# A change to a kernel

A Trainium2 kernel in raw Bass. Each change is traced through the code before it is run; then its result is given, and at the end why.

## The inputs

From the reference program:

~~~python
D_MODEL = 2048
BATCH = 1
SEQ = 256
DEPTH = 1
GRID_W = 64
N_META = 16
EPS = 1e-6
NEG_INF = -1e30
NA_HEADS = 8
NA_HEAD_DIM = 128
NA_WIN_ROWS = 8
NA_WIN_COLS = 16
NA_COL_BLOCK = 16
NA_KEY_COLS = NA_COL_BLOCK + NA_WIN_COLS
MLA_HEADS = 8
MLA_Q_RANK = 512
MLA_KV_RANK = 256
MLA_NOPE_DIM = 128
MLA_ROPE_DIM = 64
MLA_V_DIM = 128
MLA_QK_DIM = MLA_NOPE_DIM + MLA_ROPE_DIM
ROPE_THETA = 10000.0
Q_BLOCK = 128
D_FF = 5632
CONV_W = 3
NA_WIDTH = NA_HEADS * NA_HEAD_DIM
MLA_WIDTH = MLA_HEADS * MLA_V_DIM
D_MIX = NA_WIDTH + MLA_WIDTH
IN_COLS = 3 * NA_WIDTH + MLA_Q_RANK + MLA_KV_RANK + MLA_ROPE_DIM
IN_SPLITS = [NA_WIDTH, 2 * NA_WIDTH, 3 * NA_WIDTH, 3 * NA_WIDTH + MLA_Q_RANK, 3 * NA_WIDTH + MLA_Q_RANK + MLA_KV_RANK]
HEAD_DIM = 128
MOBA_HEADS = 8
MOBA_BLOCK = 256
MOBA_TOPK = 3
MOBA_Q_CHUNK = 32
SB_HEADS = 8
SB_Q_BLOCK = 128
POOL_WINDOWS = (2, 4, 8, 16)
POOL_GROUPS = len(POOL_WINDOWS)
POOL_GROUP = 256
POOL_WIDTH = POOL_GROUP * POOL_GROUPS
N_BRANCH = 3
def setup_inputs(seed=0):
    out = dict(first_inputs(seed))
    for name, value in second_inputs(seed + 1).items():
        if name != "x":
            out[name + "_2"] = value
    return out
def setup_inputs(seed=0):
    import zlib
    import numpy as np
    out = dict(_drawn_inputs(seed))
    spreads = {}
    factors = {'conv_b': 8.0,
     'norm_mix_2': 6.208,
     'norm_ffn_2': 17.829,
     'pool_scale_2': 8.0,
     'norm_final_2': 7.919,
     'rel_bias_2': 4.884}
    for name, (base, spread) in spreads.items():
        noise = np.random.default_rng([zlib.crc32(name.encode()), seed]).standard_normal(out[name].shape)
        drawn = base * np.exp(spread * noise) if base else spread * noise
        out[name] = __import__('jax').numpy.asarray(drawn.astype(out[name].dtype))
    for name, factor in factors.items():
        out[name] = (out[name] * factor).astype(out[name].dtype)
    return out
~~~

## The kernel

This version passes the check below. Parts that the changes do not touch are left out, as marked.

~~~python
from contextlib import ExitStack
import numpy as np
import concourse.bass as bass
from concourse import mybir
F32 = mybir.dt.float32
F32R = mybir.dt.float32r
ACT = mybir.ActivationFunctionType
ALU = mybir.AluOpType
AX_X = mybir.AxisListType.X
P = 128
D = 2048
DB = D // P
META = 16
SEQ = 256
L = META + SEQ
Q0 = META - 2
NQ = L - Q0
QT = 3
QR = NQ // QT
KR = -(-L // 3)
KR2 = L - 2 * KR
LN_EXP = "natural_log_exp_and_others"
HEADS = 8
EPS = 1e-6
NEG = -1e30
FF = 5632
FFB = FF // P
GRID = 64
ROWS = SEQ // GRID
RPR, RPW = 15, 2 * GRID - 1
ROPE = 64
CQB, CKVB = 4, 2
MLA_QK = 192
WINDOWS = (2, 4, 8, 16)
DISTS = 2 * SEQ - 1
BUCKETS = 32
GC = 512
CE = 1024
RING = 4
AHEAD = 2
CD = DB // 2
CF = FFB // 2
CH = HEADS // 2
VEC_SIZES = dict(mix_g=DB, ffn_g=DB, conv_w=3 * FFB, conv_b=FFB, cq_g=CQB, ckv_g=CKVB, na_q_g=1,
                 na_k_g=1, q_nope_g=1, q_rope_g=1, k_nope_g=1, k_rope_g=1, out_g=DB, mix2_g=DB,
                 ffn2_g=DB, final_g=DB, pool_scale=HEADS)
VEC = {name: sum(list(VEC_SIZES.values())[:i]) for i, name in enumerate(VEC_SIZES)}
NVEC = sum(VEC_SIZES.values())
class At:
    def __init__(self, n=0, g=0):
        self.n, self.g = n, g
    def past(self, chunks, groups):
        return At(self.n + chunks, self.g + groups)
class Turn:
    def __init__(self, at, i, chunks, groups):
        assert chunks % RING == 0
        self.first, self.i, self.chunks, self.groups = at, i, chunks, groups
def chunks_behind(at, j=0):
    return at.n + j if isinstance(at, At) else at.i * at.chunks + (at.first.n + j)
def groups_behind(at, per, j=0):
    return at.g * per + j if isinstance(at, At) else at.i * (at.groups * per) + (at.first.g * per + j)
def shifted(at, chunks, groups):
    if isinstance(at, At):
        return at.past(chunks, groups)
    return Turn(at.first.past(chunks, groups), at.i, at.chunks, at.groups)
def slot_of(at, j):
    return (at.n + j if isinstance(at, At) else at.first.n + j) % RING
def loads_of_slot(at, j):
    if isinstance(at, At):
        return (at.n + j) // RING + 1
    return at.i * (at.chunks // RING) + ((at.first.n + j) // RING + 1)
def build(nc, hT, wts, vecs, ident, ones, tril, triu, rot, cos_sin, rp, meta_b, na_mask, relT, onehot,
          neg, inv_count, out):
    NCH = wts.shape[0]
    dist_dram = nc.dram_tensor("distances", (P, HEADS, DISTS + 1), F32, kind="Internal").ap()
    with ExitStack() as ctx:
        def sb(name, shape, dt=F32):
            return ctx.enter_context(nc.sbuf_tensor(name, shape, dt))
        def sem(name):
            return ctx.enter_context(nc.semaphore(name))
# ... lines 81 to 87 left out
        ident_s = sb("ident_s", [P, P])
        ones_s = sb("ones_s", [P, P])
        rstd = sb("rstd", [P, L])
        rs_a = sb("rs_a", [P, L])
        rs_b = sb("rs_b", [P, L])
        ss = sb("ss", [P, L])
        small = sb("small", [P, 4, 3])
        quads = sb("quads", [P, 2, 4, L])
        quad_a, quad_b = quads[:, 0], quads[:, 1]
        eps_s = sb("eps_s", [P, 1])
        rot_s = sb("rot_s", [ROPE, ROPE])
        tab = sb("tab", [ROPE, 4, L])
        BIG = 90496
        arena = (nc.sbuf_usable_end - BIG) // 32 * 32
        assert nc.sbuf_base <= arena
        def at(name, offset, shape, dt=F32):
            return nc.alloc_sbuf_tensor_at(name, shape, dt, offset=arena + offset)
# ... lines 105 to 116 left out
        sq2 = at("sq2", T0, [P, 2, L])
# ... lines 118 to 121 left out
        vc = at("vc", T0 + 6528, [P, L])
        vt = at("vt", T0 + 7616, [P, 3, P])
        sx = at("sx", T0 + 9152, [P, 3, L])
        pt = at("pt", T0 + 12416, [P, 3, NQ])
        sqr = at("sqr", T0 + 12416, [ROPE, L])
        qg = at("qg", T0 + 13504, [ROPE, L])
# ... lines 128 to 157 left out
        SBN = 3 * P
# ... lines 159 to 173 left out
        acc = ctx.enter_context(nc.psum_tensor("acc", [P, 4, 512], F32))
        aux = ctx.enter_context(nc.psum_tensor("aux", [P, 4, 512], F32))
        cos_s, sin_s, kpe, kpe_sq = (tab[:, k, :] for k in range(4))
        kpe_g = quad_b[0:ROPE, 3, :]
# ... lines 178 to 182 left out
        vec_landed, consts_landed, eps_ready = sem("vec_landed"), sem("consts_landed"), sem("eps_ready")
        h_landed = [sem(f"h_landed{q}") for q in range(4)]
        xh_ready = sem("xh_ready")
        sq_ready, sq_used = sem("sq_ready"), sem("sq_used")
        x_ready = sem("x_ready")
        ss_ready, ss_sum, rs_ready = sem("ss_ready"), sem("ss_sum"), sem("rs_ready")
        lat_hi, lat_ready, lat_sum, lat_rs = sem("lat_hi"), sem("lat_ready"), sem("lat_sum"), sem("lat_rs")
        kpe_rot = sem("kpe_rot")
        silu_in, silu_out = sem("silu_in"), sem("silu_out")
        act_hi, act_ready = sem("act_hi"), sem("act_ready")
        bias_landed, bias_masked, bias_free = sem("bias_landed"), sem("bias_masked"), sem("bias_free")
        dist_landed, dist_sum, dist_ready, dist_stored = (
            sem("dist_landed"), sem("dist_sum"), sem("dist_ready"), sem("dist_stored"))
        mask_landed, tables_landed = sem("mask_landed"), sem("tables_landed")
        pool_step, pool_ready = sem("pool_step"), sem("pool_ready")
        yb_hi, gate_out = sem("yb_hi"), sem("gate_out")
        m_sum, m_hi, m_ready = sem("m_sum"), sem("m_hi"), sem("m_ready")
        hg_ready, out_ready, stored = sem("hg_ready"), sem("out_ready"), sem("stored")
        STEPS = ("sqn", "sq", "sqa", "vc", "sums", "rot", "rs", "qk", "vtp", "vt", "scores", "sx", "exp", "p", "pt", "ptc", "ptd", "pv", "out", "done")
        S = {k: {s: sem(f"{k}_{s}") for s in STEPS} for k in ("na", "mla", "moba")}
        SB = {s: sem(f"sb_{s}") for s in ("copy", "z", "v", "zs", "ln", "sp", "cum", "u", "exp", "a", "pv", "out", "done")}
        class Att:
            def __init__(self, kind, rows, tiles, keys, key_rows, scale, sx, pt, vt, osq, small, ss):
                self.sx, self.pt, self.vt, self.osq, self.small, self.ss = sx, pt, vt, osq, small, ss
                self.kind, self.rows, self.tiles, self.keys, self.scale = kind, rows, tiles, keys, scale
                self.nq = rows * tiles
                self.kt = [(k // key_rows, k, min(key_rows, keys - k)) for k in range(0, keys, key_rows)]
                self.s = S[kind]
        NA = Att("na", QR, QT, L, KR, float(P) ** -0.5, sx_na, pt_na, vt_na, osq_na, small_na, ss_na)
        MLA = Att("mla", QR, QT, L, KR, float(MLA_QK) ** -0.5, sx, pt, vt, osq, small, ss)
        MOBA = Att("moba", P, SEQ // P, SEQ, P, float(P) ** -0.5, sx, pt, vt, osq, small, ss)
        AT_CQ = At()
        AT_CKV = AT_CQ.past(CD, 1)
        AT_QUP = AT_CKV.past(CD, 1)
        AT_KVUP = AT_QUP.past(6, 4)
        AT_QKV = AT_KVUP.past(4, 4)
        AT_OUTB = AT_QKV.past(6 * CD, 6)
        AT_OUTA = AT_OUTB.past(4 * CH, 4)
        AT_FFN = AT_OUTA.past(4 * CH, 4)
        AT_DOWN = AT_FFN.past(11 * 2 * CD, 22)
        AT_IN2 = AT_DOWN.past(4 * CF, 4)
        AT_IN2S = AT_IN2.past(6 * CD, 6)
        AT_MERGEA = AT_IN2S.past(8 * CD, 8)
        AT_POOL = AT_MERGEA.past(4 * (CD + CH), 8)
        AT_MERGE = AT_POOL.past(2, 2)
        AT_OUT2 = AT_MERGE.past(4 * 2 * (CD + CH), 16)
        AT_FFN2 = AT_OUT2.past(4 * CD, 4)
        AT_DOWN2 = AT_FFN2.past(11 * 2 * CD, 22)
        AT_END = AT_DOWN2.past(4 * CF, 4)
        assert nc.sbuf_base <= arena
        assert AT_END.n + RING == NCH
        NCONST = 4 * 16
        NA_DMAS = 7
        def flat(ap):
            return ap.rearrange("p e n -> p (e n)")
        block = ctx.enter_context(nc.Block())
        @block.sync
        def _(sp):
            def load(n, slot):
                sp.dma_start(raw[:, slot, :], wts[bass.ds(n, 1)].rearrange("c p f -> p (c f)"))\
                    .then_inc(raw_landed[slot], 16)
            sp.dma_start(vec[:], vecs).then_inc(vec_landed, 16)
            def load_h(q):
                sp.dma_start(h[:, 4 * q:4 * q + 4, :], hT[:, 4 * q:4 * q + 4, :]).then_inc(h_landed[q], 16)
            load_h(0)
            load(0, 0)
            sp.wait_ge(h_landed[0], 16)
            load(1, 1)
            load_h(1)
            load(2, 2)
            sp.wait_ge(h_landed[1], 16)
            load_h(2)
            load(3, 3)
            load_h(3)
            for dst, src in ((ones_s[:], ones), (ident_s[:], ident), (tab[:, 0:2, :], cos_sin), (rot_s[:], rot)):
                sp.dma_start(dst, src).then_inc(consts_landed, 16)
            with sp.Fori(1, NCH // RING) as i:
                for s in range(RING):
                    sp.wait_ge(lo_ready, i * RING + (s + 1 - RING))
                    load(i * RING + s, s)
            for q in range(4):
# ... lines 264 to 267 left out
        def _(pool):
            pool.dma_start(onehot_s[:], onehot).then_inc(dist_landed, 16)
            pool.dma_start(neg_s[:], neg).then_inc(dist_landed, 16)
            pool.dma_start(relT_s[:], relT).then_inc(dist_landed, 16)
            pool.dma_start(triu_s[:], triu).then_inc(tables_landed, 16)
            pool.dma_start(invc[:], inv_count).then_inc(tables_landed, 16)
            pool.wait_ge(dist_ready, 1)
            pool.dma_start(dist_dram.rearrange("c h d -> h c d"), dist.unsqueeze(1).to_broadcast([HEADS, P, DISTS + 1]))\
                .then_inc(dist_stored, 16)
            pool.wait_ge(chunk_used, AT_QKV.n)
            pool.dma_start(mask_s[0:QR], na_mask).then_inc(mask_landed, 16)
            pool.memset(bias[:], 0.0).then_inc(bias_free, 1)
            pool.wait_ge(mask_landed, 16)
            with pool.Fori(0, HEADS) as i:
# ... lines 282 to 284 left out
                for r in range(ROWS):
                    a = 0
                    while a < GRID:
# ... lines 288 to 291 left out
                        dst = bias[q % QR:q % QR + n, q // QR, META:L].rearrange("p (r c) -> p r c", c=GRID)
                        pool.dma_start(dst, src).then_inc(bias_landed, 16)
                        a += n
                pool.wait_ge(bias_landed, i * (16 * NA_DMAS) + 16 * NA_DMAS)
                pool.tensor_tensor(bias[0:QR], bias[0:QR], mask_s[0:QR], ALU.add).then_inc(bias_masked, 1)
            pool.wait_ge(dist_stored, 16)
            pool.wait_ge(chunk_used, AT_IN2.n + 1)
            with pool.Fori(0, HEADS) as i:
                pool.wait_ge(bias_free, i + (HEADS + 1))
                for t in range(2):
                    pool.dma_start(bias2[:, t, :],
                                   bass.AP(dist_dram.tensor, i * (DISTS + 1) + (SEQ - 1 - t * P),
                                           [[HEADS * (DISTS + 1) - 1, P], [1, SEQ]])).then_inc(bias_landed, 16)
            pool.wait_ge(MOBA.s["done"], HEADS + 1)
            pool.dma_start(tril_s[:], tril).then_inc(tables_landed, 16)
            pool.wait_ge(bank_free, 4 + 4 * AT_MERGEA.g)
            pool.wait_ge(tables_landed, 48)
            steps = [0]
            def then(ins):
                steps[0] += 1
                ins.then_inc(pool_step, 1)
                pool.wait_ge(pool_step, steps[0])
# ... lines 314 to 331 left out
            def high_part(at, j):
                j += AHEAD
                act.wait_ge(raw_landed[slot_of(at, j)], loads_of_slot(at, j) * 16)
                if not (isinstance(at, At) and at.n + j < RING):
                    act.wait_ge(chunk_used, chunks_behind(at, j - RING + 1))
                act.activation(whi[:, slot_of(at, j), :], raw[:, slot_of(at, j), :], ACT.Copy).then_inc(hi_ready, 1)
            def high_parts(at, count, first=0):
                for j in range(first, count):
                    high_part(at, j)
            def inv_rms(dst, src, n_features, wait, wait_n, done):
                act.wait_ge(wait, wait_n)
                act.activation(dst, src, ACT.Ln, scale=1.0 / n_features, bias=eps_s[:, 0:1])
                act.drain()
                act.activation(dst, dst, ACT.Exp, scale=-0.5).then_inc(done, 1)
            def residual(at, b0, gain, cols, dst_cols, chunks, first=0):
                high_parts(at, chunks, first)
                for ob in range(4):
                    act.wait_ge(bank_free, groups_behind(at, 4, 4 + ob + 1))
                    if gain is not None:
                        act.activation(xh[:, bass.ds(b0 + ob, 1), dst_cols], h[:, bass.ds(b0 + ob, 1), cols],
                                       ACT.Copy, scale=vec[:, bass.ds(b0 + (VEC[gain] + ob), 1)])\
                            .then_inc(xh_ready, 1)
                n = cols.stop - cols.start
                act.activation(quad_b[:, :, 0:n], h[:, bass.ds(b0, 4), cols], ACT.Square).then_inc(sq_ready, 1)
            def exponentials(a, hd):
                act.wait_ge(a.s["sx"], hd + 1)
                src, scale = (aux, a.scale) if a is MLA else (a.sx, 1.0)
                for t in range(a.tiles):
                    last = act.activation(a.sx[0:a.rows, t, 0:a.keys], src[0:a.rows, t, 0:a.keys], ACT.Exp,
                                          bias=a.small[0:a.rows, 0, t:t + 1], scale=scale,
                                          accum_out=a.small[0:a.rows, 1, t:t + 1])
                last.then_inc(a.s["exp"], 1)
            def copy_transposed(a, hd):
                act.wait_ge(a.s["pt"], hd + 1)
                r = a.kt[0][2]
                act.activation(a.pt[0:r, 0:2, 0:a.nq], aux[0:r, 0:2, 0:a.nq], ACT.Copy).then_inc(a.s["ptc"], 1)
            def copy_values_transposed(a):
                act.activation(flat(a.vt[0:KR, 0:2, :]), aux[0:KR, 3, 0:2 * P], ACT.Copy)
                act.activation(a.vt[0:KR2, 2, :], aux[0:KR2, 3, 2 * P:3 * P], ACT.Copy).then_inc(a.s["vt"], 1)
            def outputs(a, hd, dst, gain):
                act.wait_ge(a.s["pv"], hd + 1)
                act.activation(flat(dst[:, bass.ds(hd, 1), 0:NQ]), aux[:, 3, 0:NQ], ACT.Copy,
                               scale=vec[:, bass.ds(hd + gain, 1)])
                act.activation(a.osq[:], aux[:, 3, 0:NQ], ACT.Square).then_inc(a.s["out"], 1)
            def mla_squares(hd):
                act.activation(sq2[:, 0, :], flat(qnope[:, bass.ds(hd, 1), :]), ACT.Square)
                act.activation(sq2[:, 1, :], flat(knope[:, bass.ds(hd, 1), :]), ACT.Square).then_inc(MLA.s["sqn"], 1)
                act.activation(vc[:], flat(vmla[:, bass.ds(hd, 1), :]), ACT.Copy)
            def mla_rope_squares(hd):
                act.activation(sqr[:], flat(qrope[:, bass.ds(hd, 1), :]), ACT.Square)
                act.activation(qg[:], flat(qrope[:, bass.ds(hd, 1), :]), ACT.Copy,
                               scale=vec[0:ROPE, VEC["q_rope_g"]:VEC["q_rope_g"] + 1]).then_inc(MLA.s["sq"], 1)
            def na_squares(hd):
                act.wait_ge(bank_free, 4 + 4 * (AT_QKV.g + 3 * (hd // 4) + 2))
                act.activation(sq2_na[:], qkv[:, 0:2 * HEADS, :].rearrange("p (s e) n -> p s e n", e=HEADS)
                               [:, :, hd, :], ACT.Square).then_inc(NA.s["sq"], 1)
            def na_values(hd):
                act.wait_ge(bank_free, 4 + 4 * (AT_QKV.g + 3 * (hd // 4) + 3))
                act.activation(vc_na[:], qkv[:, 2 * HEADS + hd, :], ACT.Copy).then_inc(NA.s["vc"], 1)
# ... lines 391 to 407 left out
            def latent(at, k0, blocks, gain, c0):
                act.wait_ge(bank_free, groups_behind(at, 4, 4 + 4))
                for k in range(blocks):
                    act.activation(lath[:, k0 + k, c0:L], quad_a[:, k, c0:L], ACT.Copy,
                                   scale=vec[:, gain + k:gain + k + 1])
                return act.activation(quad_b[:, 0:blocks, c0:L], quad_a[:, 0:blocks, c0:L], ACT.Square)
# ... lines 414 to 493 left out
            def norm_in_first_group(at, k):
                high_parts(at, CD - 1)
                inv_rms(rstd[:], aux[:, 3, 0:L], D, ss_sum, k, rs_ready)
                high_part(at, CD - 1)
            def ffn(start, turn0, k, before_silu):
                def turn(at, i, first):
                    norm_in_first_group(at, k) if first else high_parts(at, CD)
                    high_parts(shifted(at, CD, 1), before_silu)
                    act.wait_ge(silu_in, i + (turn0 + 1))
                    act.activation(quad_b[:, :, 0:SEQ], quad_b[:, :, 0:SEQ], ACT.Silu).then_inc(silu_out, 1)
                    high_parts(shifted(at, CD, 1), CD, before_silu)
                    act.wait_ge(bank_free, groups_behind(at, 4, 4 + 8))
                    act.activation(acth[:, bass.ds(i * 4, 4), :], quad_a[:, :, 0:SEQ], ACT.Copy).then_inc(act_hi, 1)
                turn(start, 0, True)
                with act.Fori(1, 11) as i:
                    turn(Turn(start, i, 2 * CD, 2), i, False)
# ... lines 510 to 536 left out
            def gate(at):
                act.wait_ge(bank_free, groups_behind(at, 4, 4 + 4))
                act.activation(quad_a[:, :, 0:SEQ], quad_a[:, :, 0:SEQ], ACT.Sigmoid).then_inc(gate_out, 1)
# ... lines 540 to 592 left out
            def times_final_g(b):
                act.activation(h[:, b, META:L], h[:, b, META:L], ACT.Copy,
                               scale=vec[:, VEC["final_g"] + b:VEC["final_g"] + b + 1]).then_inc(hg_ready, 1)
# ... lines 596 to 610 left out
        def _(dve):
            def low_part(at, j):
                j += AHEAD
                dve.wait_ge(hi_ready, chunks_behind(at, j + 1))
                dve.tensor_tensor(wlo[:, slot_of(at, j), :], raw[:, slot_of(at, j), :],
                                  whi[:, slot_of(at, j), :].bitcast(F32), ALU.subtract).then_inc(lo_ready, 1)
            def low_parts(at, count, first=0):
                for j in range(first, count):
                    low_part(at, j)
            def wait_block(at, chunks, ob):
                if ob < 3:
                    dve.wait_ge(block_done, groups_behind(at, 3, ob + 1))
                else:
                    dve.wait_ge(chunk_used, chunks_behind(at, chunks))
            def times_rms(at, chunks, dst, cols, scale=None, rows=P):
                scale = rstd if scale is None else scale
                n = cols.stop - cols.start
                for ob in range(4):
                    wait_block(at, chunks, ob)
                    dve.tensor_tensor(dst(ob), acc[0:rows, ob, 0:n], scale[0:rows, cols], ALU.mult)\
                        .then_inc(bank_free, 1)
            def add_squares(n):
                for ob in range(4):
                    if ob:
                        dve.drain()
                    last = dve.tensor_tensor(ss[:, L - n:L], ss[:, L - n:L], quad_b[:, ob, 0:n], ALU.add)
                return last
            def residual(at, b0, chunks, gain, cols, dst_cols, xh0, sq0, scale=None, first=0):
                low_parts(at, chunks, first)
                n = cols.stop - cols.start
                for ob in range(4):
# ... lines 642 to 647 left out
                    hb = flat(h[:, bass.ds(b0 + ob, 1), cols])
                    dve.tensor_tensor(hb, src, hb, ALU.add).then_inc(bank_free, 1)
                if sq0 is None:
                    return
# ... lines 652 to 661 left out
            def scaled_scores(a, hd, bias=None, bias_ready=None):
                R, T, K = a.rows, a.tiles, a.keys
                dve.wait_ge(a.s["scores"], hd + 1)
                if bias is None:
                    dve.tensor_reduce(a.small[0:R, 3, 0:T], aux[0:R, 0:T, 0:K], AX_X, ALU.max, negate=True)
                    dve.drain()
                    dve.tensor_scalar(a.small[0:R, 0, 0:T], a.small[0:R, 3, 0:T], a.scale, None, ALU.mult)\
                        .then_inc(a.s["sx"], 1)
                    return
                dve.wait_ge(*bias_ready)
                dve.scalar_tensor_tensor(a.sx[0:R, 0:T, 0:K], aux[0:R, 0:T, 0:K], a.scale, bias[0:R, 0:T, 0:K],
                                         ALU.mult, ALU.add).then_inc(bias_free, 1)
                dve.drain()
                dve.tensor_reduce(a.small[0:R, 0, 0:T], a.sx[0:R, 0:T, 0:K], AX_X, ALU.max, negate=True)\
                    .then_inc(a.s["sx"], 1)
            def probabilities(a, hd):
                R, T, K = a.rows, a.tiles, a.keys
                dve.wait_ge(a.s["exp"], hd + 1)
                dve.reciprocal(a.small[0:R, 2, 0:T], a.small[0:R, 1, 0:T])
                dve.drain()
                for t in range(T):
                    last = dve.tensor_scalar(a.sx[0:R, t, 0:K], a.sx[0:R, t, 0:K], a.small[0:R, 2, t:t + 1], None,
                                             ALU.mult)
                last.then_inc(a.s["p"], 1)
            def copy_transposed(a, hd):
                dve.wait_ge(a.s["pt"], hd + 1)
                dve.tensor_copy(a.pt[0:KR2, 2, 0:a.nq], aux[0:KR2, 2, 0:a.nq]).then_inc(a.s["ptd"], 1)
            def outputs(a, hd, hi, lo, gain):
                dve.wait_ge(a.s["out"], hd + 1)
                dve.scalar_tensor_tensor(flat(lo[:, bass.ds(hd, 1), 0:NQ]), aux[:, 3, 0:NQ], vec[:, bass.ds(hd + gain, 1)],
                                         flat(hi[:, bass.ds(hd, 1), 0:NQ]).bitcast(F32), ALU.mult, ALU.subtract)
                dve.tensor_tensor(a.ss[:, Q0:L], a.ss[:, Q0:L], a.osq[:], ALU.add).then_inc(a.s["done"], 1)
            def add_rope_squares(hd):
                dve.wait_ge(MLA.s["sq"], hd + 1)
                dve.tensor_tensor(sq2[0:ROPE, 0, :], sq2[0:ROPE, 0, :], sqr[:], ALU.add).then_inc(MLA.s["sqa"], 1)
            def mla_rotate(hd):
                dve.wait_ge(MLA.s["sums"], hd + 1)
                dve.tensor_tensor(sqr[:], aux[0:ROPE, 2, 0:L], sin_s, ALU.mult).then_inc(MLA.s["rot"], 1)
                dve.tensor_tensor(qg[:], qg[:], cos_s, ALU.mult)
            def mla_normed(hd):
                dve.wait_ge(MLA.s["rs"], hd + 1)
                dve.scalar_tensor_tensor(qn[:, 0:NQ], flat(qnope[:, bass.ds(hd, 1), Q0:L]),
                                         vec[:, VEC["q_nope_g"]:VEC["q_nope_g"] + 1], sq2[:, 0, Q0:L],
                                         ALU.mult, ALU.mult)
                dve.drain()
                dve.tensor_tensor(sqr[:], sqr[:], qg[:], ALU.add)
                dve.scalar_tensor_tensor(kn[:], flat(knope[:, bass.ds(hd, 1), :]),
                                         vec[:, VEC["k_nope_g"]:VEC["k_nope_g"] + 1], sq2[:, 1, :],
                                         ALU.mult, ALU.mult)
                dve.tensor_tensor(kr[:], kpe, sq2[0:ROPE, 1, :], ALU.mult)
                dve.drain()
                dve.tensor_tensor(qr[:, 0:NQ], sqr[:, Q0:L], sq2[0:ROPE, 0, Q0:L], ALU.mult)\
                    .then_inc(MLA.s["qk"], 1)
            def na_normed(hd):
                dve.wait_ge(NA.s["rs"], hd + 1)
                dve.scalar_tensor_tensor(qn_na[:, 0:NQ], qkv[:, hd, Q0:L],
                                         vec[:, VEC["na_q_g"]:VEC["na_q_g"] + 1], sq2_na[:, 0, Q0:L], ALU.mult, ALU.mult)
                dve.scalar_tensor_tensor(kn_na[:], qkv[:, HEADS + hd, :],
                                         vec[:, VEC["na_k_g"]:VEC["na_k_g"] + 1], sq2_na[:, 1, :], ALU.mult, ALU.mult)\
                    .then_inc(NA.s["qk"], 1)
            dve.memset(eps_s[:], EPS)
            dve.memset(ss[:], 0.0)
# ... lines 724 to 729 left out
                dve.sem_inc(a.s["done"], 1)
# ... lines 731 to 759 left out
            wait_block(AT_CKV, CD, 3)
            dve.tensor_tensor(kpe, acc[0:ROPE, 2, 0:L], rstd[0:ROPE, :], ALU.mult).then_inc(bank_free, 2)
            dve.wait_ge(lat_hi, 2)
            for k in range(CKVB):
# ... lines 764 to 772 left out
                    dve.wait_ge(lat_rs, 1)
                if g < 2:
                    times_rms(at, c, lambda ob: qnope[:, 4 * g + ob, Q0:L], slice(Q0, L), rs_a)
                else:
                    times_rms(at, c, lambda ob: qrope[:, 4 * (g - 2) + ob, Q0:L], slice(Q0, L), rs_a, ROPE)
                done += c
            dve.wait_ge(kpe_rot, 1)
            dve.tensor_tensor(kpe, aux[0:ROPE, 2, 0:L], sin_s, ALU.mult)
            dve.tensor_tensor(kpe_g, kpe_g, cos_s, ALU.mult)
            dve.drain()
            dve.tensor_tensor(kpe, kpe, kpe_g, ALU.add)
            for g in range(4):
                at = AT_KVUP.past(g, g)
                low_parts(at, 1)
                if g == 0:
                    dve.wait_ge(lat_rs, 2)
                times_rms(at, 1, lambda ob: (knope if g < 2 else vmla)[:, 4 * (g % 2) + ob, :], slice(0, L), rs_b)
            dve.wait_ge(dist_sum, 1)
            dve.tensor_tensor(dist, aux[0:HEADS, 0, 0:DISTS + 1], neg_s[:], ALU.add).then_inc(dist_ready, 1)
            dve.memset(ss_na[:], 0.0)
            for j in range(6 * CD):
                hd, step = j // 6, j % 6
                na = hd - 4
                def evict_group():
                    if j % CD == CD - 1:
                        half, part = divmod(j // CD, 3)
                        c0 = 0 if part else Q0
                        times_rms(AT_QKV.past(j - CD + 1, j // CD), CD,
                                  lambda ob: qkv[:, part * HEADS + 4 * half + ob, c0:L], slice(c0, L))
                if step == 0:
                    dve.wait_ge(MLA.s["sqn"], hd + 1)
                    dve.tensor_tensor(sq2[0:ROPE, 1, :], sq2[0:ROPE, 1, :], kpe_sq, ALU.add)
                    if hd:
                        outputs(MLA, hd - 1, mixbh, mixbl, VEC["out_g"] + HEADS)
                    add_rope_squares(hd)
                    low_part(AT_QKV, j)
                    if na >= 0:
                        na_normed(na)
                elif step == 1:
                    mla_rotate(hd)
                    low_part(AT_QKV, j)
                    evict_group()
                    mla_normed(hd)
                elif step == 2:
                    if na == 0:
                        dve.wait_ge(dist_stored, 16)
# ... lines 819 to 943 left out
            def gates(at):
                times_rms(at, CD, lambda ob: quad_a[:, ob, 0:SEQ], slice(META, L))
            def branch(at, i, gate_n, dst):
                dve.wait_ge(gate_out, gate_n)
                for ob in range(4):
                    wait_block(at, CH, ob)
                    dve.tensor_tensor(dst(ob), acc[:, ob, 0:SEQ], quad_a[:, ob, 0:SEQ], ALU.mult).then_inc(bank_free, 1)
# ... lines 951 to 1020 left out
        def _(pe):
# ... lines 1022 to 1039 left out
            def group(at, chunks, *args, waits={}, **kwargs):
                for j in range(chunks):
                    if j in waits:
                        pe.wait_ge(*waits[j])
                    chunk(at, j, chunks, *args, **kwargs)
            def token_sums(wait, n_wait, of=ss):
                pe.wait_ge(wait, n_wait)
                pe.matmul(aux[:, 3, 0:L], ones_s[:], of[:], start=True, stop=True).then_inc(ss_sum, 1)
            def norm_in_first_group(at, x_hi, x_lo, n, x0):
                for j in range(CD):
                    if j % 2 == 0:
                        pe.wait_ge(x_ready, x0 + j // 2 + 1)
                    chunk(at, j, CD, x_hi, x_lo, n)
                    if j == CD - 2:
                        token_sums(x_ready, x0 + 4)
            def transpose_probabilities(a, hd):
                pe.wait_ge(a.s["p"], hd + 1)
                for t in range(a.tiles):
                    for kt, k, nk in a.kt:
                        last = pe.transpose(aux[0:nk, kt, t * a.rows:(t + 1) * a.rows], a.sx[0:a.rows, t, k:k + nk],
                                            ident_s[0:a.rows, 0:a.rows])
                last.then_inc(a.s["pt"], 1)
            def weigh_values(a, hd):
                pe.wait_ge(a.s["ptc"], hd + 1)
                if len(a.kt) > 2:
                    pe.wait_ge(a.s["ptd"], hd + 1)
                for kt, k, nk in a.kt:
                    last = pe.matmul(aux[:, 3, 0:a.nq], a.vt[0:nk, kt, :], a.pt[0:nk, kt, 0:a.nq], start=kt == 0,
                                     stop=kt == len(a.kt) - 1)
                last.then_inc(a.s["pv"], 1)
            def transpose_values(src, tiles):
                for kt, k, nk in tiles:
                    last = pe.transpose(aux[0:nk, 3, kt * P:kt * P + P], src[:, k:k + nk], ident_s[:])
                return last
            def x1(t):
                return lambda kt: t[:, kt, :]
            def x2(t):
                return lambda kt: t[:, kt, 0:SEQ]
            def xq(t):
                return lambda kt: t[:, kt, 0:NQ]
            def xtail(t):
                return lambda kt: t[:, kt, Q0:L]
            for j in range(CD):
                pe.wait_ge(x_ready, j + 1)
                chunk(AT_CQ, j, CD, xtail(xh), xtail(xl), NQ)
                if j == CD - 2:
                    pe.wait_ge(consts_landed, NCONST)
                    token_sums(sq_used, 4)
            for j in range(CD):
# ... lines 1089 to 1099 left out
                group(AT_QUP.past(4 + g, 2 + g), 1, xtail(lath), xtail(latl), NQ, width=ROPE, row=4 * ROPE, per_chunk=4)
            pe.wait_ge(lat_hi, 2)
            pe.wait_ge(lat_rs, 1)
            for k in range(CKVB):
                last = pe.matmul(aux[:, 3, 0:L], ones_s[:], quad_b[:, k, :], start=k == 0, stop=k == CKVB - 1)
            last.then_inc(lat_sum, 1)
            pe.matmul(aux[0:ROPE, 2, 0:L], rot_s[:], kpe_g, start=True, stop=True).then_inc(kpe_rot, 1)
            pe.wait_ge(lat_ready, 2)
            for g in range(4):
                group(AT_KVUP.past(g, g), 1, lambda kt: lath[:, CQB + kt, :], lambda kt: latl[:, CQB + kt, :], L)
            pe.wait_ge(dist_landed, 48)
            pe.matmul(aux[0:HEADS, 0, 0:DISTS + 1], relT_s[:], onehot_s[:], start=True, stop=True).then_inc(dist_sum, 1)
            def mla_sums(hd):
                pe.wait_ge(MLA.s["sqa"], hd + 1)
                pe.wait_ge(MLA.s["done"], hd + 1)
                for k in range(2):
                    pe.matmul(aux[:, k, 0:L], ones_s[:], sq2[:, k, :], start=True, stop=True)
                transpose_values(vc, MLA.kt)
                pe.matmul(aux[0:ROPE, 2, 0:L], rot_s[:], qg[:], start=True, stop=True).then_inc(MLA.s["sums"], 1)
            def mla_scores(hd):
                pe.wait_ge(MLA.s["qk"], hd + 1)
                for t in range(QT):
                    pe.matmul(aux[0:QR, t, 0:L], qn[:, t * QR:(t + 1) * QR], kn[:], start=True, stop=False)
                for t in range(QT):
                    last = pe.matmul(aux[0:QR, t, 0:L], qr[:, t * QR:(t + 1) * QR], kr[:], start=False, stop=True)
                last.then_inc(MLA.s["scores"], 1)
            def na_sums(hd):
                pe.wait_ge(NA.s["sq"], hd + 1)
                for s in range(2):
                    last = pe.matmul(aux[:, s, 0:L], ones_s[:], sq2_na[:, s, :], start=True, stop=True)
                last.then_inc(NA.s["sums"], 1)
            def na_scores(hd):
                pe.wait_ge(NA.s["qk"], hd + 1)
                for t in range(QT):
                    last = pe.matmul(aux[0:QR, t, 0:L], qn_na[:, t * QR:(t + 1) * QR], kn_na[:], start=True, stop=True)
                last.then_inc(NA.s["scores"], 1)
            def na_values(hd):
                pe.wait_ge(NA.s["vc"], hd + 1)
                pe.wait_ge(NA.s["done"], hd + 1)
                transpose_values(vc_na, NA.kt).then_inc(NA.s["vtp"], 1)
            for j in range(6 * CD):
                if j // CD % 3 == 0:
# ... lines 1142 to 1146 left out
                if step == 0:
                    if na >= 0:
                        pe.wait_ge(NA.s["rs"], na + 1)
                    mla_sums(hd)
                elif step == 1 and na >= 0:
                    pe.wait_ge(MLA.s["rs"], hd + 1)
                    pe.wait_ge(MLA.s["rot"], hd + 1)
                    na_scores(na)
                    pe.wait_ge(MLA.s["vt"], hd + 1)
                    na_values(na)
                elif step == 2:
                    if na >= 0:
                        pe.wait_ge(NA.s["sx"], na + 1)
                    mla_scores(hd)
                elif step == 3 and na >= 0:
                    pe.wait_ge(MLA.s["exp"], hd + 1)
                    transpose_probabilities(NA, na)
                elif step == 4:
# ... lines 1165 to 1167 left out
                elif step == 5:
                    if na >= 0:
                        pe.wait_ge(NA.s["done"], na + 2)
                    weigh_values(MLA, hd)
                    if na >= -1:
                        na_sums(na + 1)
            for hd in range(4, HEADS):
                at = AT_OUTB.past((hd - 4) * CH, hd - 4)
                for j in range(CH):
                    chunk(at, j, CH, xq(mixbh), xq(mixbl), NQ)
                    if j == 0:
                        na_scores(hd)
                        pe.wait_ge(MLA.s["done"], HEADS + 1)
                    elif j == 1 and hd == 4:
                        token_sums(ss_ready, 1)
# ... lines 1183 to 1190 left out
            for j in range(CH):
                pe.wait_ge(NA.s["done"], 2 * j + 3)
                if j == 2:
                    token_sums(ss_ready, 2, ss_na)
# ... lines 1195 to 1197 left out
            def ffn(start, c0, c1, n, x0):
                def turn(at, first):
                    xs = (lambda kt: xh[:, kt, c0:c0 + n], lambda kt: xl[:, kt, c0:c0 + n], n)
                    norm_in_first_group(at, *xs, x0) if first else group(at, CD, *xs)
                    group(shifted(at, CD, 1), CD, lambda kt: xh[:, kt, c1:c1 + SEQ], lambda kt: xl[:, kt, c1:c1 + SEQ],
                          SEQ)
                turn(start, True)
                with pe.Fori(1, 11) as i:
                    turn(Turn(start, i, 2 * CD, 2), False)
            def down(start, a0):
                with pe.Fori(0, 2) as i:
                    for k in range(2):
                        group(shifted(Turn(start, i, 2 * CF, 2), k * CF, k), CF, x1(acth), x1(actl), SEQ,
                              waits={0: (act_ready, a0 + 10), CF - 2: (act_ready, a0 + 11)})
# ... lines 1212 to 1294 left out
def _blocks(a, n):
    return np.ascontiguousarray(np.asarray(a).reshape(n, P).T)
def _chunks(w, c0, c1, rows=2, width=GC):
    part = w[:, c0:c1]
    if c1 - c0 < width:
        part = np.concatenate([part, np.zeros((w.shape[0], width - (c1 - c0)), w.dtype)], axis=1)
    n = w.shape[0] // (rows * P)
    return part.reshape(n, rows, P, width).transpose(0, 2, 1, 3).reshape(n, P, rows * width)
# ... lines 1303 to 1307 left out
    def groups(w, lo=0, hi=None):
        for c in range(lo, w.shape[1] if hi is None else hi, GC):
            stream.append(_chunks(w, c, c + GC))
# ... lines 1311 to 1351 left out
    wts = np.concatenate(stream)
    def column(a, n=P):
        c = np.zeros((P, 1), np.float32)
        c[:n, 0] = a
        return c
# ... lines 1357 to 1367 left out
    vecs = np.concatenate([cols[k] for k in VEC_SIZES], axis=1)
    tokens = np.concatenate([f["meta_tokens"], f["x"][0]], axis=0)
    hT = tokens.T.reshape(DB, P, L).transpose(1, 0, 2)
# ... lines 1371 to 1374 left out
    rp = np.stack([rows[:, :, GRID - 1 - c:2 * GRID - 1 - c] for c in range(GRID)])
    return dict(hT=hT, wts=wts, vecs=vecs, rp=rp, meta_b=f["na_meta_bias"][0], relT=f["rel_bias_2"].T, **_constants())
def _constants():
    f4 = np.float32
    i = np.arange(P)
    half = ROPE // 2
    rot = np.zeros((ROPE, ROPE), f4)
    rot[np.arange(half) + half, np.arange(half)] = -1
    rot[np.arange(half), np.arange(half) + half] = 1
    inv = (f4(10000.0) ** (-np.arange(0, ROPE, 2, dtype=f4) / f4(ROPE))).astype(f4)
    ang = np.concatenate([inv, inv])[:, None] * np.arange(L, dtype=f4)[None, :]
    c = np.arange(GRID)
    start = np.clip(c - 8, 0, GRID - 16)
    seen = (c[None] >= start[:, None]) & (c[None] < start[:, None] + 16)
    mask = np.zeros((NQ, L), f4)
    mask[2:, META:] = np.where(np.tile(seen, (ROWS, ROWS)), 0.0, NEG)
# ... lines 1391 to 1395 left out
    onehot = np.zeros((BUCKETS, DISTS + 1), f4)
    causal = dist >= 0
    onehot[bucket[causal], np.arange(DISTS)[causal]] = 1
    neg = np.zeros((HEADS, DISTS + 1), f4)
    neg[:, :DISTS][:, ~causal] = NEG
    count = np.minimum(np.arange(META)[None] + 1, np.array(WINDOWS)[:, None]).astype(f4)
    return dict(ident=np.eye(P, dtype=f4), ones=np.ones((P, P), f4), tril=(i[:, None] > i[None]).astype(f4),
                triu=(i[:, None] < i[None]).astype(f4), rot=rot, cos_sin=np.stack([np.cos(ang), np.sin(ang)], axis=1).astype(f4),
                na_mask=mask.reshape(QT, QR, L).transpose(1, 0, 2), onehot=onehot, neg=neg,
                inv_count=np.broadcast_to(f4(1) / count, (P, len(WINDOWS), META)))
_ARGS = ("hT", "wts", "vecs", "ident", "ones", "tril", "triu", "rot", "cos_sin", "rp", "meta_b", "na_mask", "relT",
         "onehot", "neg", "inv_count")
def kernel(**inputs):
    import concourse.bacc as bacc
    from concourse.bass_utils import run_bass_kernel_spmd
    nc = bacc.Bacc("TRN2", target_bir_lowering=False, num_devices=1)
    given = _layout(inputs)
    arrays, args = {}, []
    for name in _ARGS:
        a = np.ascontiguousarray(given[name])
        arrays[f"in_{name}"] = a
        args.append(nc.dram_tensor(f"in_{name}", a.shape, F32, kind="ExternalInput").ap())
    out = nc.dram_tensor("out_T", (P, DB, SEQ), F32, kind="ExternalOutput").ap()
    build(nc, *args, out)
    r = run_bass_kernel_spmd(nc, [arrays], core_ids=[0])
    got = np.asarray(r.results[0]["out_T"])
    return np.ascontiguousarray(got.transpose(2, 1, 0).reshape(1, SEQ, D))
~~~

## The check

Each version is built for the chip and then run in the instruction-level simulator with its race detector on. The run must end, and the outputs must be finite and agree with the reference within bounds. A version can fail by a data race, a semaphore race, a deadlock, NaN or inf, wrong values, a read of memory that it has not written, or a refusal by the build. The simulator fills memory that was never written with NaN and refuses most reads of bytes that still belong to an earlier tile.

## Change 1, to the kernel above

~~~diff
--- before.py
+++ after.py
@@ -69,7 +69,7 @@
     if isinstance(at, At):
         return (at.n + j) // RING + 1
     return at.i * (at.chunks // RING) + ((at.first.n + j) // RING + 1)
-def build(nc, hT, wts, vecs, ident, ones, tril, triu, rot, cos_sin, rp, meta_b, na_mask, relT, onehot,
+def build(nc, hT, wts, vecs, ident, ones, tril, triu, cos_sin, rp, meta_b, na_mask, relT, onehot,
           neg, inv_count, out):
     NCH = wts.shape[0]
     dist_dram = nc.dram_tensor("distances", (P, HEADS, DISTS + 1), F32, kind="Internal").ap()
@@ -95,7 +95,6 @@
         quads = sb("quads", [P, 2, 4, L])
         quad_a, quad_b = quads[:, 0], quads[:, 1]
         eps_s = sb("eps_s", [P, 1])
-        rot_s = sb("rot_s", [ROPE, ROPE])
         tab = sb("tab", [ROPE, 4, L])
         BIG = 90496
         arena = (nc.sbuf_usable_end - BIG) // 32 * 32
@@ -187,7 +186,6 @@
         x_ready = sem("x_ready")
         ss_ready, ss_sum, rs_ready = sem("ss_ready"), sem("ss_sum"), sem("rs_ready")
         lat_hi, lat_ready, lat_sum, lat_rs = sem("lat_hi"), sem("lat_ready"), sem("lat_sum"), sem("lat_rs")
-        kpe_rot = sem("kpe_rot")
         silu_in, silu_out = sem("silu_in"), sem("silu_out")
         act_hi, act_ready = sem("act_hi"), sem("act_ready")
         bias_landed, bias_masked, bias_free = sem("bias_landed"), sem("bias_masked"), sem("bias_free")
@@ -198,7 +196,7 @@
         yb_hi, gate_out = sem("yb_hi"), sem("gate_out")
         m_sum, m_hi, m_ready = sem("m_sum"), sem("m_hi"), sem("m_ready")
         hg_ready, out_ready, stored = sem("hg_ready"), sem("out_ready"), sem("stored")
-        STEPS = ("sqn", "sq", "sqa", "vc", "sums", "rot", "rs", "qk", "vtp", "vt", "scores", "sx", "exp", "p", "pt", "ptc", "ptd", "pv", "out", "done")
+        STEPS = ("sqn", "sq", "sqa", "vc", "sums", "rs", "qk", "vtp", "vt", "scores", "sx", "exp", "p", "pt", "ptc", "ptd", "pv", "out", "done")
         S = {k: {s: sem(f"{k}_{s}") for s in STEPS} for k in ("na", "mla", "moba")}
         SB = {s: sem(f"sb_{s}") for s in ("copy", "z", "v", "zs", "ln", "sp", "cum", "u", "exp", "a", "pv", "out", "done")}
         class Att:
@@ -231,7 +229,7 @@
         AT_END = AT_DOWN2.past(4 * CF, 4)
         assert nc.sbuf_base <= arena
         assert AT_END.n + RING == NCH
-        NCONST = 4 * 16
+        NCONST = 3 * 16
         NA_DMAS = 7
         def flat(ap):
             return ap.rearrange("p e n -> p (e n)")
@@ -254,7 +252,7 @@
             load_h(2)
             load(3, 3)
             load_h(3)
-            for dst, src in ((ones_s[:], ones), (ident_s[:], ident), (tab[:, 0:2, :], cos_sin), (rot_s[:], rot)):
+            for dst, src in ((ones_s[:], ones), (ident_s[:], ident), (tab[:, 0:2, :], cos_sin)):
                 sp.dma_start(dst, src).then_inc(consts_landed, 16)
             with sp.Fori(1, NCH // RING) as i:
                 for s in range(RING):
@@ -691,20 +689,24 @@
                 dve.scalar_tensor_tensor(flat(lo[:, bass.ds(hd, 1), 0:NQ]), aux[:, 3, 0:NQ], vec[:, bass.ds(hd + gain, 1)],
                                          flat(hi[:, bass.ds(hd, 1), 0:NQ]).bitcast(F32), ALU.mult, ALU.subtract)
                 dve.tensor_tensor(a.ss[:, Q0:L], a.ss[:, Q0:L], a.osq[:], ALU.add).then_inc(a.s["done"], 1)
-            def add_rope_squares(hd):
+            def rotated(dst, src):
+                dve.tensor_tensor(dst[0:ROPE // 2], src[ROPE // 2:ROPE], sin_s[ROPE // 2:ROPE], ALU.mult)
+                dve.tensor_tensor(dst[ROPE // 2:ROPE], src[0:ROPE // 2], sin_s[0:ROPE // 2], ALU.mult)
+                dve.drain()
+                dve.tensor_tensor(src, src, cos_s, ALU.mult)
+                dve.drain()
+                dve.tensor_tensor(dst, dst, src, ALU.add)
+            def add_key_rope_squares(hd):
+                dve.wait_ge(MLA.s["sqn"], hd + 1)
+                dve.tensor_tensor(sq2[0:ROPE, 1, :], sq2[0:ROPE, 1, :], kpe_sq, ALU.add)
+            def add_query_rope_squares(hd):
                 dve.wait_ge(MLA.s["sq"], hd + 1)
                 dve.tensor_tensor(sq2[0:ROPE, 0, :], sq2[0:ROPE, 0, :], sqr[:], ALU.add).then_inc(MLA.s["sqa"], 1)
-            def mla_rotate(hd):
-                dve.wait_ge(MLA.s["sums"], hd + 1)
-                dve.tensor_tensor(sqr[:], aux[0:ROPE, 2, 0:L], sin_s, ALU.mult).then_inc(MLA.s["rot"], 1)
-                dve.tensor_tensor(qg[:], qg[:], cos_s, ALU.mult)
             def mla_normed(hd):
                 dve.wait_ge(MLA.s["rs"], hd + 1)
                 dve.scalar_tensor_tensor(qn[:, 0:NQ], flat(qnope[:, bass.ds(hd, 1), Q0:L]),
                                          vec[:, VEC["q_nope_g"]:VEC["q_nope_g"] + 1], sq2[:, 0, Q0:L],
                                          ALU.mult, ALU.mult)
-                dve.drain()
-                dve.tensor_tensor(sqr[:], sqr[:], qg[:], ALU.add)
                 dve.scalar_tensor_tensor(kn[:], flat(knope[:, bass.ds(hd, 1), :]),
                                          vec[:, VEC["k_nope_g"]:VEC["k_nope_g"] + 1], sq2[:, 1, :],
                                          ALU.mult, ALU.mult)
@@ -776,11 +778,8 @@
                 else:
                     times_rms(at, c, lambda ob: qrope[:, 4 * (g - 2) + ob, Q0:L], slice(Q0, L), rs_a, ROPE)
                 done += c
-            dve.wait_ge(kpe_rot, 1)
-            dve.tensor_tensor(kpe, aux[0:ROPE, 2, 0:L], sin_s, ALU.mult)
-            dve.tensor_tensor(kpe_g, kpe_g, cos_s, ALU.mult)
-            dve.drain()
-            dve.tensor_tensor(kpe, kpe, kpe_g, ALU.add)
+            dve.wait_ge(consts_landed, NCONST)
+            rotated(kpe, kpe_g)
             for g in range(4):
                 at = AT_KVUP.past(g, g)
                 low_parts(at, 1)
@@ -800,16 +799,15 @@
                         times_rms(AT_QKV.past(j - CD + 1, j // CD), CD,
                                   lambda ob: qkv[:, part * HEADS + 4 * half + ob, c0:L], slice(c0, L))
                 if step == 0:
-                    dve.wait_ge(MLA.s["sqn"], hd + 1)
-                    dve.tensor_tensor(sq2[0:ROPE, 1, :], sq2[0:ROPE, 1, :], kpe_sq, ALU.add)
+                    add_key_rope_squares(hd)
                     if hd:
                         outputs(MLA, hd - 1, mixbh, mixbl, VEC["out_g"] + HEADS)
-                    add_rope_squares(hd)
+                    add_query_rope_squares(hd)
                     low_part(AT_QKV, j)
                     if na >= 0:
                         na_normed(na)
                 elif step == 1:
-                    mla_rotate(hd)
+                    rotated(sqr[:], qg[:])
                     low_part(AT_QKV, j)
                     evict_group()
                     mla_normed(hd)
@@ -1103,7 +1101,6 @@
             for k in range(CKVB):
                 last = pe.matmul(aux[:, 3, 0:L], ones_s[:], quad_b[:, k, :], start=k == 0, stop=k == CKVB - 1)
             last.then_inc(lat_sum, 1)
-            pe.matmul(aux[0:ROPE, 2, 0:L], rot_s[:], kpe_g, start=True, stop=True).then_inc(kpe_rot, 1)
             pe.wait_ge(lat_ready, 2)
             for g in range(4):
                 group(AT_KVUP.past(g, g), 1, lambda kt: lath[:, CQB + kt, :], lambda kt: latl[:, CQB + kt, :], L)
@@ -1114,8 +1111,7 @@
                 pe.wait_ge(MLA.s["done"], hd + 1)
                 for k in range(2):
                     pe.matmul(aux[:, k, 0:L], ones_s[:], sq2[:, k, :], start=True, stop=True)
-                transpose_values(vc, MLA.kt)
-                pe.matmul(aux[0:ROPE, 2, 0:L], rot_s[:], qg[:], start=True, stop=True).then_inc(MLA.s["sums"], 1)
+                transpose_values(vc, MLA.kt).then_inc(MLA.s["sums"], 1)
             def mla_scores(hd):
                 pe.wait_ge(MLA.s["qk"], hd + 1)
                 for t in range(QT):
@@ -1150,7 +1146,6 @@
                     mla_sums(hd)
                 elif step == 1 and na >= 0:
                     pe.wait_ge(MLA.s["rs"], hd + 1)
-                    pe.wait_ge(MLA.s["rot"], hd + 1)
                     na_scores(na)
                     pe.wait_ge(MLA.s["vt"], hd + 1)
                     na_values(na)
@@ -1378,9 +1373,7 @@
     f4 = np.float32
     i = np.arange(P)
     half = ROPE // 2
-    rot = np.zeros((ROPE, ROPE), f4)
-    rot[np.arange(half) + half, np.arange(half)] = -1
-    rot[np.arange(half), np.arange(half) + half] = 1
+    sign = np.where(np.arange(ROPE) < half, 1, -1)[:, None]
     inv = (f4(10000.0) ** (-np.arange(0, ROPE, 2, dtype=f4) / f4(ROPE))).astype(f4)
     ang = np.concatenate([inv, inv])[:, None] * np.arange(L, dtype=f4)[None, :]
     c = np.arange(GRID)
@@ -1400,10 +1393,10 @@
     neg[:, :DISTS][:, ~causal] = NEG
     count = np.minimum(np.arange(META)[None] + 1, np.array(WINDOWS)[:, None]).astype(f4)
     return dict(ident=np.eye(P, dtype=f4), ones=np.ones((P, P), f4), tril=(i[:, None] > i[None]).astype(f4),
-                triu=(i[:, None] < i[None]).astype(f4), rot=rot, cos_sin=np.stack([np.cos(ang), np.sin(ang)], axis=1).astype(f4),
+                triu=(i[:, None] < i[None]).astype(f4), cos_sin=np.stack([np.cos(ang), np.sin(ang) * sign], axis=1).astype(f4),
                 na_mask=mask.reshape(QT, QR, L).transpose(1, 0, 2), onehot=onehot, neg=neg,
                 inv_count=np.broadcast_to(f4(1) / count, (P, len(WINDOWS), META)))
-_ARGS = ("hT", "wts", "vecs", "ident", "ones", "tril", "triu", "rot", "cos_sin", "rp", "meta_b", "na_mask", "relT",
+_ARGS = ("hT", "wts", "vecs", "ident", "ones", "tril", "triu", "cos_sin", "rp", "meta_b", "na_mask", "relT",
          "onehot", "neg", "inv_count")
 def kernel(**inputs):
     import concourse.bacc as bacc
~~~

### Trace

1. The hunks, in order.
 - The `rot` argument, the tile `rot_s` and the semaphores `kpe_rot` and step `"rot"` go; `NCONST` goes from 64 to 48.
 - The constants loop issues three DMAs on `consts_landed`.
 - `rotated(dst, src)` is new. `mla_rotate` goes. The two rope-square additions become `add_key_rope_squares` and `add_query_rope_squares`. `mla_normed` loses one drain and one add.
 - The key path waits `consts_landed` and calls `rotated(kpe, kpe_g)`.
 - The head loop calls `rotated(sqr[:], qg[:])` at step 1.
 - PE loses two rotation matmuls into `aux[0:64, 2]` and the `rot` wait. `sums` moves to the last value transpose.
 - `_constants` signs the sine table.

2. Values. The old product was `rot.T @ x`. With `rot[i+32, i] = -1`, row i < 32 was `-x[i+32]`; with `rot[i, i+32] = 1`, row i+32 was `x[i]`. Now `dst[0:32] = src[32:64] * sin_s[32:64]`, and `sign` is -1 for rows 32 to 63. The angle uses `concatenate([inv, inv])`, so rows i and i+32 share a sine and the result is `-x[i+32]*sin`. Rows 32 to 63 take `src[0:32]*sin_s[0:32]` with sign +1. Row 5: `-x[37]*sin5`; row 40: `x[8]*sin8`. Both agree. `sign[:, None]` has shape (64, 1), and `.astype(f4)` restores float32. The sine table has no other printed user.

3. Operand legality. The first op reads two SBUF inputs that both start at partition 32 and writes at 0; the second reads both at 0 and writes at 32. The Trainium skill's VectorE page warns of a hang when the two SBUF inputs of one instruction start in different quadrants. Here they start in the same one, so neither op is of that kind. That page's model treats an output in another quadrant than the inputs as an instruction that is merely held. Each op covers 32 partitions, reached through dim 0.

4. Hazards inside `rotated`. Ops 1 and 2 write disjoint halves of `dst`. A drain stands before `src *= cos`, so their reads of `src` are over. Another drain stands before `dst += src`, which covers both read-after-writes. For `kpe`, the next DVE work writes `wlo`, then `knope` and `vmla`; `kr` reads `kpe` much later, after semaphore waits that come from other engines.

5. Is `kpe_g` ready for DVE without `kpe_rot`? Its writer lies in left-out lines. PE used to read it behind the printed `lat_hi >= 2` and `lat_rs >= 1`. DVE passes `dve.wait_ge(lat_hi, 2)` just after writing `kpe`, and `lat_rs, 1` in the QUP loop, both before `rotated`. The same two increments therefore stand before the new first read. They also stand before the first overwrite of `kpe`, as they did through `kpe_rot`. The remaining PE matmuls there read `quad_b[:, 0]` and `[:, 1]`, while `kpe_g` is block 3, so changing it disturbs no reader.

6. Is the table ready? `cos_s` and `sin_s` reached DVE through PE before. DVE now waits `consts_landed >= 48`, the sum of exactly three DMAs of 16, so no subset can meet it. The printed PE wait uses `NCONST` too. In the head loop DVE has already passed this wait.

7. Is `qg` ready at step 1? ACT writes `sqr`, then `qg`, whose increment is `MLA.s["sq"]`. DVE waits `sq >= hd+1` in `add_query_rope_squares` at step 0 of the same head. For hd = 0 that is 1, for hd = 7 it is 8. That closes the read.

8. The lost `sums` wait also ordered the read of `sqr` in `add_query_rope_squares` before its overwrite at step 1. Can the overwrite come early? Both are VectorE instructions, with at least one `low_part` between them. The VectorE page says that the next op does not start until the pipe empties, and that a held op starts only when earlier ones have finished. Its caveat concerns a read after a write, where data may not have landed; here the earlier access is the read. Op 1 writes at quadrant 0 from inputs in quadrant 32, whereas the intervening `low_part` reads from partition 0, so op 1 is held by that page's model as well. The overwrite cannot pass the read. This is the least heavily fenced place in the change.

9. Hazards in `mla_normed`. The final add of `rotated` writes `sqr`; its reader is the `qr` op. Between them stand `low_part`, the `rs` wait, `qn`, `kn`, `kr` and `dve.drain()`. The removed drain only protected the add that has moved. `qn` and `kn` read `sq2`, written by ACT under `rs`.

10. Overlays. `pt` spans offsets 12416 to 15656 from T0; `sqr` is 12416 to 13504 and `qg` 13504 to 14592, both inside `pt`. ACT's write of `pt` waits `MLA.s["pt"]`, which follows `p`, `scores` and `qk`. `qk` sits on the `qr` op, after all of `rotated`. DVE's own `pt` block starts at 14576, sharing 16 bytes with `qg`, and comes behind the same chain. For the next head, ACT's refill of `qg` sits in left-out lines. The DVE accesses of `qg` still precede `qk`, and PE no longer reads `qg`, so whatever waits cover the refill now have fewer readers to protect against.

11. PE side. `transpose_values` returns its last transpose, which carries `sums`. PE completes matmuls in program order by the TensorE page, so the sums in banks 0 and 1 and the values in bank 3 are done by then. At step 1 `na_scores` writes banks 0 to 2 after `MLA.s["rs"]`. The `rot` wait protected only DVE's read of bank 2, which is gone. For hd < 4, `mla_scores` waits `qk`, which follows `rs`. `na_values` still waits `vt` before reusing bank 3.

12. Did the `sums` wait protect any other DVE work? `low_part` has its own `hi_ready`. `evict_group` falls at step 1 for j = 7 and 31; its last block waits `chunk_used` and the others `block_done`, and it writes separate `qkv` rows. `mla_normed` waits `rs`. No wait of the printed text needs an increment that was removed, and the only new wait is met by SP's unconditional DMAs, so no cycle appears. SBUF use shrinks and the arena is tied to the end of memory.

13. Weighing. Nothing printed leads to a failure. The riskiest new access is the overwrite of `sqr` at step 1 without `sums`; in-order VectorE execution closes it against the earlier read, and `sq >= hd+1` closes it against ACT. The next riskiest is DVE's direct use of `kpe_g`, closed by `lat_hi, 2` and `lat_rs, 1`. The forecast is a pass, with some doubt left for the unseen ACT lines.

Verdict before the run: it passes the check (chance of passing: 85 in 100).

### Result

The version failed with a data race.

~~~text
RaceCondition: Single-core race (core 0)
WRITE(sqr_69) without proper synchronization with prior op READ(sqr_69) which is DVE instruction #119, but this WRITE is only synchronized with DVE instructions through #116.
Prior Instruction I-3214 : DVE TensorTensor wait:S[mla_sq]>=1 out=[dt.float32@sq2_60_set:[[544, 64], [1, 272]]] in=[dt.float32@sq2_60_set:[[544, 64], [1, 272]], dt.float32@sqr_69_set:[[272, 64], [1, 272]]] op=AluOpType.add  update:S[mla_sqa]++1
Current Instruction I-3217 : DVE TensorTensor out=[dt.float32@sqr_69_set:[[272, 32], [1, 272]]] in=[dt.float32@qg_70_set+8704:[[272, 32], [1, 272]], dt.float32@tab_set+35088:[[1088, 32], [1, 272]]] op=AluOpType.mult 
~~~

## Trying a fix

The message names DVE instruction #119, I-3214: the add in `add_query_rope_squares` for head 0, which reads `sqr` and increments `mla_sqa`. I-3217 is the first multiply of `rotated(sqr[:], qg[:])`; it overwrites rows 0 to 31 of `sqr` while ordered only behind DVE instructions through #116. Step 8 of the trace saw this pair but took issue order on VectorE for enough. The old `mla_rotate` first waited for `sums >= hd + 1`, which PE raised after waiting for `sqa >= hd + 1`, so the read was over; the change dropped that wait. A repair has to put a completion of the read before the overwrite. A wait for `sqa` does so without bringing PE back into the rotation, which the `sums` wait would. The key call has its waits for `lat_hi` and `lat_rs`.

~~~diff
--- before.py
+++ after.py
@@ -808,4 +808,5 @@
                         na_normed(na)
                 elif step == 1:
+                    dve.wait_ge(MLA.s["sqa"], hd + 1)
                     rotated(sqr[:], qg[:])
                     low_part(AT_QKV, j)
~~~

The add that reads `sqr` raises `sqa` to `hd + 1` when it completes, and it precedes the wait on the same queue, so the wait is met and both half writes follow the read. The next `sqa` increment comes after the wait in the next head, so the count stays exact. The remaining risk is a second hazard that the `sums` wait also covered; the printed waits for `out`, `sq`, `rs` and `hi_ready` seem to close those. Chance of passing: 88 in 100.

The patched version passed the check.

The run confirms that completion of the `sqr` read before the overwrite was what the check lacked; the patched version was not run on a chip. The one added wait cures the fault for all eight heads and orders little beyond that read. It keeps PE out of the rotation and gives up only the freedom of `rotated` to begin before that add completes. The printed code shows no second place to mend.

## Why change 1 failed

The rule comes from the message and the repair that passed: in this check, program order on VectorE does not order a write after an earlier read; a wait or a drain must. Before the change the `sums` chain served as that wait.

On a chip likely no harm (not run): the overwriting op's inputs start at partition 32, `low_part`'s at 0, so the VectorE page's model holds it until earlier Vector instructions finish.

The trace in hindsight. Step 8 found the exact pair and closed it wrongly, with "The overwrite cannot pass the read." It took VectorE order and the held model as enough for the check, without finding a wait or drain. Step 13 repeats the error with "in-order VectorE execution closes it against the earlier read". The paraphrase in step 8 that the next op waits for an empty pipe also omitted the page's sentence that a next op not held starts earlier.

The printed code showed the need: `rotated` itself puts a drain between the ops that read `src` and the op that overwrites it, which step 4 relied on.

Step 3 misstates the held model, which compares starts with those of earlier instructions, not an output with its own inputs. "Quadrant 32" in step 8 means partition 32.

Step 10 miscounts. `NQ` is 258, so `pt` ends at 15512, its third block starts at 14480, and it shares 112 bytes with `qg`. The conclusion there does not change.

To carry over. When a change removes a cross-engine wait, check whether its chain also proved an earlier access on the same engine complete. In this checker a VectorE overwrite of bytes that an earlier VectorE op read needs a drain, or a wait that proves that read complete, even where the engine would hold the op.
